# A change to a kernel

A Trainium2 kernel in raw Bass. Each change is traced through the code before it is run; then its result is given, and at the end why.

## The inputs

From the reference program:

~~~python
D_MODEL = 1024
BATCH = 1
SEQ = 256
DEPTH = 2
HEAD_DIM = 64
A_HEADS = 8
B_HEADS = 4
C_HEADS = 4
A_WIDTH = A_HEADS * HEAD_DIM
B_WIDTH = B_HEADS * HEAD_DIM
C_WIDTH = C_HEADS * HEAD_DIM
MIX_WIDTH = A_WIDTH + B_WIDTH + C_WIDTH
MOBA_BLOCK = 256
MOBA_TOPK = 3
MOBA_QCHUNK = 128
RET_CHUNK = 256
MLSTM_CHUNK = 128
PAD_MULT = 256
CONV_K = 4
RMS_EPS = 1e-6
HEAD_NORM_EPS = 1e-5
ROPE_BASE = 10000.0
SPLIT_SIZES = [A_WIDTH] * 4 + [B_WIDTH] * 4 + [C_WIDTH] * 5 + [C_HEADS, C_HEADS]
N_IN = sum(SPLIT_SIZES)
DEPTH_2 = 1
GRID_W = 64
D_MIX = D_MODEL
N_Q_HEADS = 8
N_KV_HEADS = 2
GQA_GROUP = N_Q_HEADS // N_KV_HEADS
ATTN_W = N_Q_HEADS * HEAD_DIM
KV_W = N_KV_HEADS * HEAD_DIM
LRU_W = D_MIX - ATTN_W
LRU_BLOCKS = 8
LRU_BW = LRU_W // LRU_BLOCKS
LRU_C = 8.0
CONV_W = 4
CONV_PAD_L = 2
ROPE_THETA = 10000.0
ROPE_HALF = HEAD_DIM // 2
Q_BLOCK = 128
N_EXPERTS = 32
TOP_K = 4
D_FF = D_MODEL
SWIGLU_ALPHA = 1.702
SWIGLU_LIMIT = 7.0
MOE_BLOCK = 256
NORM_EPS = 1e-5
def setup_inputs(seed=0):
    out = dict(first_inputs(seed))
    for name, value in second_inputs(seed + 1).items():
        if name != "x":
            out[name + "_2"] = value
    return out
def setup_inputs(seed=0):
    import zlib
    import numpy as np
    out = dict(_drawn_inputs(seed))
    spreads = {}
    factors = {'b_gate_2': 8.0, 'b_up_2': 24.172, 'b_down_2': 8.0}
    for name, (base, spread) in spreads.items():
        noise = np.random.default_rng([zlib.crc32(name.encode()), seed]).standard_normal(out[name].shape)
        drawn = base * np.exp(spread * noise) if base else spread * noise
        out[name] = __import__('jax').numpy.asarray(drawn.astype(out[name].dtype))
    for name, factor in factors.items():
        out[name] = (out[name] * factor).astype(out[name].dtype)
    return out
~~~

## The kernel

This version passes the check below. Parts that the changes do not touch are left out, as marked.

~~~python
from contextlib import ExitStack
import numpy as np
import concourse.bass as bass
from concourse import mybir
F32 = mybir.dt.float32
BF16 = mybir.dt.bfloat16
I32 = mybir.dt.int32
U32 = mybir.dt.uint32
ALU = mybir.AluOpType
ACT = mybir.ActivationFunctionType
AX = mybir.AxisListType.X
P = 128
D = 1024
S = 256
TC = S // P
KC = D // P
HD = 64
DEPTH = 2
# ... lines 19 to 24 left out
E = 32
TOPK = 4
T = 64
SLOTS = 6
SLOT = 4096
CAUSAL = 3 * P
# ... lines 31 to 33 left out
IN_GROUPS = [(4096, 264), (3072, 512), (0, 512), (512, 512), (3584, 512),
# ... lines 35 to 38 left out
EXPERT_LOADS = [("w_gate_2", 0), ("w_up_2", 0), ("w_gate_2", 1), ("w_up_2", 1), ("w_down_2", 0), ("w_down_2", 1)]
EXPERT_TURNS = len(EXPERT_LOADS)
TR_L, PJ_L, SC_L = 16, 18, 27
ARG_L, RES_L, POW_L = 8, 11, 3
OUT_L = 4
PJ_0, OUT_0 = 5, 2
# ... lines 45 to 52 left out
def shape_constants():
    f = np.float32
    p = np.arange(P)
    t = {}
    t["ident"] = np.eye(P, dtype=f)
    t["ones"] = np.ones((P, P), f)
    swap = (p // HD) * HD + (p % HD + HD // 2) % HD
    t["swap"] = np.eye(P, dtype=f)[:, swap]
    half = HD // 2
    theta = (1.0 / (f(10000.0) ** np.linspace(0.0, 1.0, half, dtype=f))).astype(f)
    ang = (np.arange(S, dtype=f)[None, :] * theta[p % half][:, None]).astype(f)
    sign = np.where(p % HD < half, -1.0, 1.0).astype(f)
    t["ret_cos"] = np.cos(ang).astype(f)
    t["ret_sin"] = (np.sin(ang) * sign[:, None]).astype(f)
    lg = np.log(1.0 - 2.0 ** (-5.0 - np.arange(B_HEADS, dtype=f))).astype(f)
    dec = []
    for h in range(B_HEADS):
        for m0, n0, n1 in ((0, 0, 256), (128, 128, 256)):
            diff = (np.arange(n0, n1)[None, :] - (m0 + p)[:, None]).astype(f)
            dec.append(np.where(diff >= 0, np.exp(lg[h] * np.maximum(diff, 0)), 0.0) * SCALE)
    t["decay"] = np.concatenate(dec, 1).astype(f)
    dist = [(q0 + p)[:, None] - np.arange(n)[None, :] for q0, n in ((0, 128), (128, 256))]
    dist = np.concatenate(dist, 1).astype(f)
    t["dist"] = np.where(dist >= 0, dist, 1e30).astype(f)
    t["tri"] = (p[:, None] <= p[None, :]).astype(f)
    t["before"] = (p[:, None] < p[None, :]).astype(f)
    inv = (f(10000.0) ** (-np.arange(16, dtype=f) / 16)).astype(f)
    for name, fn in (("rope_cos", np.cos), ("rope_sin", np.sin)):
# ... lines 81 to 87 left out
        t[name] = np.concatenate(cols, 1)
    t["iota64"] = np.tile(np.arange(T, dtype=f), (P, 2))
    t["iota32"] = np.tile(np.arange(E, dtype=f), (P, 1))
    t["row_head"] = np.concatenate([np.repeat((p == h).astype(f)[:, None], P, 1) for h in range(C_HEADS)], 1)
    at, pos = {}, 0
    for k, v in t.items():
        at[k] = (pos, v.shape[1])
        pos += v.shape[1]
    return np.concatenate([v.astype(f) for v in t.values()], 1), at
def build(nc, ins, out):
    consts_at = ins["consts_at"]
    ctx = ExitStack()
    with ctx:
        def sb(name, shape, dt=F32):
# ... lines 102 to 108 stand in the diff
            return const[:, a:a + n]
# ... lines 110 to 124 stand in the diff
        small = sb("small", [P, 256])
        wr = sb("wr", [P, KC, E])
        mem1 = sb("mem1", [P, 8 * S])
        mem2 = sb("mem2", [P, 4 * 260])
# ... lines 129 to 141 stand in the diff
        rotB = mem3[:, 0:4 * S].rearrange("p (c s) -> p c s", c=4)
        qkC = mem3[:, 4 * S:].rearrange("p (c s) -> p c s", c=4)
        wC = mem4[:, :].rearrange("p (h n) -> p h n", h=C_HEADS)
        sB = wC
        prob = mem5[:, 0:4 * CAUSAL].rearrange("p (h n) -> p h n", h=4)
        probT = mem5[:, 4 * CAUSAL:].rearrange("p (h n) -> p h n", h=2)
        rw = mem5[0:C_HEADS, :].rearrange("p (r n) -> p r n", r=9)
        xn_flat = xn[:, :, :].rearrange("p c d -> p (c d)")
        yBC = xn_flat[:, 0:512].rearrange("p (g d) -> p g d", d=HD)
        tmp = xn_flat[:, 512:1024].rearrange("p (g d) -> p g d", d=HD)
# ... lines 152 to 157 left out
        flat2 = lambda a: a[:, :, :].rearrange("p c n -> p (c n)")
        gate = [[four(mem1[:, 0:4 * S]), four(mem1[:, 4 * S:8 * S])], [four(flat2(vA)), four(flat2(vgB))]]
        decay2 = [agT, eg]
# ... lines 161 to 163 left out
        qk = mem4[:, 0:1280].rearrange("p (c h d) -> p c h d", c=TC, h=Q_HEADS + KV_HEADS)
# ... lines 165 to 169 left out
        ao = agT
# ... lines 171 to 173 left out
            return small[:, 136 + 8 * i:144 + 8 * i]
        top_at = sb("top_at", [P, TC, 8], U32)
        n_more, n_before = sb("n_more", [P, E], I32), sb("n_before", [P, E], I32)
        at = [0]
        def piece(*shape):
            n = int(np.prod(shape))
            a = mem2[:, at[0]:at[0] + n]
            at[0] += n
            return a if len(shape) == 1 else a.rearrange("p (c n) -> p c n", c=shape[0])
        logits, mask, expL, gates, half_gates = (piece(TC, E) for _ in range(5))
# ... lines 184 to 191 stand in the diff
        xTx, yx_sb = mem5[:, 0:512], mem5[:, 512:1024]
        gT, gTx = mem5[:, 1024:1280], mem5[:, 1280:1536]
        sel = mem5[:, 1536:1664].rearrange("p (c n) -> p c n", c=TC)
        selg = mem5[:, 1664:1920].rearrange("p (c n) -> p c n", c=TC)
        bsel = mem5[:, 1920:1984]
        bank = [ctx.enter_context(nc.psum_tensor(f"bank{i}", [P, 512], F32)) for i in range(8)]
        PJ, TR, SC = bank[0:4], bank[4:6], bank[6:8]
        LB = [bank[6], bank[7], bank[4], bank[5]]
        GB, UB, YB, XS, XTB, HTB, OB = bank[0], bank[1], bank[2], bank[3], bank[4], bank[5], bank[6:8]
# ... lines 201 to 207 stand in the diff
        xn_ready = sem("xn_ready")
        xw_ready = sem("xw_ready")
        tr_ready, tr_used = sem("tr_ready"), sem("tr_used")
        pj_ready, pj_used = sem("pj_ready"), sem("pj_used")
        sc_ready, sc_used = sem("sc_ready"), sem("sc_used")
        out_ready = sem("out_ready")
        act_arg, act_res = sem("act_arg"), sem("act_res")
        pow_arg, pow_res = sem("pow_arg"), sem("pow_res")
        probs_ready = sem("probs_ready")
        rows_ready = sem("rows_ready")
        qkC_ready, rotB_ready = sem("qkC_ready"), sem("rotB_ready")
        yC_ready, yB_ready, agT_done = sem("yC_ready"), sem("yB_ready"), sem("agT_done")
        fills = sem("fills")
        dve_step = sem("dve_step")
        ex_step = sem("ex_step")
        xc_ready, lru_w_in, lru_w_zero = sem("xc_ready"), sem("lru_w_in"), sem("lru_w_zero")
        qk_ready, lru_ready, y2_ready = sem("qk_ready"), sem("lru_ready"), sem("y2_ready")
        bias_zero, bias_in, bdown_in, wr_in = sem("bias_zero"), sem("bias_in"), sem("bdown_in"), sem("wr_in")
        mask_ready, gates_ready, count_ready = sem("mask_ready"), sem("gates_ready"), sem("count_ready")
        out_done = sem("out_done")
        ex = {n: sem("ex_" + n) for n in
              ("sel", "xs", "xs_out", "xt", "xt_out", "gu", "gc", "eg", "h", "ht", "ht_out", "y", "y_out",
               "selg", "gt", "gt_out", "o", "acc", "pe", "dve", "act", "bsel")}
# ... lines 231 to 242 left out
        def param(dst, src):
            param_loads.append((dst, src))
# ... lines 245 to 249 left out
        for name, key, pat in (("norm1_g_2", "norm1", "(c p) -> c p"), ("conv_w_2", "conv_w", "t (c p) -> (t c) p"),
                               ("conv_b_2", "conv_b", "(c p) -> c p"), ("lru_ba_2", "ba", "d (c p) -> (d c) p"),
                               ("lru_bi_2", "bi", "d (c p) -> (d c) p"), ("lru_lam_2", "lam", "d (c p) -> (d c) p"),
                               ("attn_out_g_2", "attn_g", "(c p) -> c p"), ("lru_out_g_2", "lru_g", "(c p) -> c p"),
                               ("norm2_g_2", "norm2", "(c p) -> c p")):
            src = ins[name][0].rearrange(pat, p=P)
            param(rows[COL2[key]:COL2[key] + src.shape[0], :], src)
        param(hw_all[:, :, 0, :], ins["ret_norm_w"].partition_broadcast(P))
        param(hw_all[:, :, 1, :], ins["mlstm_norm_w"].partition_broadcast(P))
        param(qkw[:, 0, :], ins["q_norm_g_2"][0].partition_broadcast(P))
        param(qkw[:, 1, :], ins["k_norm_g_2"][0].partition_broadcast(P))
# ... lines 261 to 266 stand in the diff
            sp.dma_start(x[:, :, :], ins["x"][0].rearrange("(c p) d -> p c d", p=P)).then_inc(x_in, 16)
            for dst, src in param_loads[0::2]:
                sp.dma_start(dst, src).then_inc(params_in, 16)
            sp.wait_ge(params_in, 16 * N_PARAM_LOADS)
            def load(slot, dst, src):
                sp.dma_start(dst, src).then_inc(w_in_slot[slot], 16)
            def load_cols(slot, w, c0, n):
                load(slot, ring[:, slot, 0:KC * n].rearrange("p (k n) -> p k n", n=n),
                     w[:, c0:c0 + n].rearrange("(k p) n -> p k n", p=P))
            def slot_free(turn, l):
                if turn >= SLOTS:
                    sp.wait_ge(pj_ready, l * PJ_L + (PJ_0 + 2 * (turn - SLOTS + 1)))
                elif turn in (3, 4):
                    sp.wait_ge(out_ready, l * OUT_L + (OUT_0 - 4 + turn))
                else:
                    sp.wait_ge(pj_ready, l * PJ_L + [1, 3, 5, 0, 0, 1][turn])
                sp.sem_inc(load_begun, 1)
            with sp.Fori(0, DEPTH) as l:
                w_in = ins["w_in"][bass.ds(l, 1)].rearrange("a k n -> (a k) n")
                w_out = ins["w_out"][bass.ds(l, 1)].rearrange("a k n -> (a k) n")
                for turn in range(LAYER_TURNS - 1):
                    slot_free(turn, l)
                    if turn < len(IN_GROUPS):
                        load_cols(turn % SLOTS, w_in, *IN_GROUPS[turn])
                    else:
                        load_cols(turn % SLOTS, w_out, 512 * (turn - len(IN_GROUPS)), 512)
            for turn in range(BLOCK2_TURNS):
                slot_free(turn, DEPTH)
                if turn < len(IN2_GROUPS):
# ... lines 296 to 317 stand in the diff
        @block.gpsimd
        def _(pool):
            def load(dst, src, s):
                pool.dma_start(dst, src).then_inc(s, 16)
            load(wr[:, :, :], ins["w_router_2"][0].rearrange("(k p) n -> p k n", p=P), wr_in)
            load(roww[:, :], ins["final_norm_w"].partition_broadcast(P), roww_in)
            pool.memset(vC[:, :, :, HD:HD + 1], 1.0).then_inc(fills, 1)
            minus_half = small[:, 224:256]
            pool.memset(minus_half, -0.5).then_inc(fills, 1)
            def power(n, count):
# ... lines 328 to 331 left out
            pool.wait_ge(w_in_slot[1], 16)
            load(const[:, 2 * P:], ins["consts"][:, 2 * P:], consts_in)
            with pool.Fori(1, DEPTH * POW_L) as i:
# ... lines 335 to 343 left out
            pool.wait_ge(x_ready, 2 * DEPTH + 4)
            load(roww[:, :], ins["norm2_g_2"][0].partition_broadcast(P), roww_in)
            power2(20)
            power2(4)
            pool.wait_ge(x_ready, 2 * DEPTH + 6)
            pool.memset(bias[:, :, :], 0.0).then_inc(bias_zero, 1)
            pool.wait_ge(bias_zero, 1)
            load(bias[0:E, 0, :], ins["b_gate_2"][0], bias_in)
            load(bias[0:E, 1, :], ins["b_up_2"][0], bias_in)
            load(bdown[:, :], ins["b_down_2"][0], bdown_in)
            power2(2)
            pool.wait_ge(xn_ready, DEPTH + 2)
            load(roww[:, :], ins["final_g_2"].partition_broadcast(P), roww_in)
            power2(2)
        @block.scalar
        def _(act):
            A = nc.scalar.activation
            for dst, src in param_loads[1::2]:
                act.dma_start(dst, src).then_inc(params_in, 16)
            act.dma_start(gb_all[:, :, :], ins["gate_bias"].rearrange("l (g h) -> h l g", g=2),
# ... lines 364 to 370 stand in the diff
                    i = A(unread[:, c, :], src[:, c, :], ACT.Square, accum_out=small[:, at + c:at + 1 + c])
                i.then_inc(act_res, 1)
            with act.Fori(0, DEPTH) as l:
                def unit(u):
                    act.wait_ge(pj_ready, l * PJ_L + (PJ_0 + u + 1))
                    return PJ[u % 4]
                def used(i):
                    i.then_inc(pj_used, 1)
                def arg(n):
                    act.wait_ge(act_arg, l * ARG_L + n)
# ... lines 381 to 390 left out
                squares(x_ready, 2 * l, x, xn)
# ... lines 392 to 402 left out
                for c in range(2):
                    b = unit(4 + c)
                    used(A(qkA[:, 2 * c:2 * c + 2, :], b[:, :].rearrange("p (c s) -> p c s", c=2), ACT.Copy, scale=SCALE))
                    if c == 0:
                        arg(3)
                        result(A(eg[:, :, :], qkC[:, :, :], ACT.Tanh, scale=0.5))
# ... lines 409 to 422 left out
                for c in range(TC):
                    b = unit(10 + c)
                    used(A(vA[:, c, :], b[:, :], ACT.Copy))
                softmax_exp(1)
                act.wait_ge(qkC_ready, l + 1)
                for c in range(2):
                    b = unit(12 + c)[:, :].rearrange("p (c s) -> p c s", c=2)
                    A(agT[:, 2 * c:2 * c + 2, :], b, ACT.Copy)
                    used(A(eg[:, 2 * c:2 * c + 2, :], b, ACT.Tanh, scale=0.5))
# ... lines 432 to 435 left out
                for c in range(TC):
                    b = unit(16 + c)
                    A(vgB[:, c, :], b[:, :], ACT.Copy)
                    used(A(eB[:, c, :], b[:, 256:512], ACT.Tanh, scale=0.5))
# ... lines 440 to 455 left out
            squares(x_ready, 2 * DEPTH, x, mem3[:, :].rearrange("p (c d) -> p c d", c=TC))
            squares(xw_ready, 0, xn, mem1[:, :].rearrange("p (c d) -> p c d", c=TC), 66)
# ... lines 458 to 500 left out
            for dst, src in ((sqL, gate[0][0]), (sqA, ao)):
                arg2()
                A(dst[:, :, :], src[:, :, :], ACT.Square).then_inc(act_res, 1)
            squares(x_ready, 2 * DEPTH + 4, x, xn)
# ... lines 505 to 508 left out
            act.sem_inc(ex["y_out"], 1)
            act.wait_ge(ex["xs"], 1)
            by_chunk = lambda a: a.rearrange("q (p c) -> q c p", c=4)
            as_chunks = lambda a: a.rearrange("q (c p) -> q c p", c=4)
            A(as_chunks(xs_sb), by_chunk(XS[:, :]), ACT.Copy).then_inc(ex["xs_out"], 1)
            act.wait_ge(count_ready, 2)
            with act.Fori(0, E) as e:
                first = act.value_load(n_before[0:1, bass.ds(e, 1)], min_val=0, max_val=16)
                more = act.value_load(n_more[0:1, bass.ds(e, 1)], min_val=0, max_val=3)
                with act.If(more > 0):
                    with act.Fori(0, more) as b:
                        j = first + b
                        pe_at = lambda n: act.wait_ge(ex["pe"], j * 7 + n)
                        dve_at = lambda n: act.wait_ge(ex["dve"], j * 7 + n)
                        pe_at(1)
                        A(as_chunks(xs_sb), by_chunk(XS[:, :]), ACT.Copy).then_inc(ex["act"], 1)
                        dve_at(3)
                        A(tanh_g, g_sb, ACT.Tanh, scale=SWIGLU_ALPHA / 2).then_inc(ex["act"], 1)
                        pe_at(4)
                        A(hT_sb, HTB[:, :], ACT.Copy).then_inc(ex["act"], 1)
                        pe_at(5)
                        A(yx_sb, YB[:, :], ACT.Copy).then_inc(ex["act"], 1)
                act.wait_ge(ex["gc"], e + 1)
                A(tanh_g, g_sb, ACT.Tanh, scale=SWIGLU_ALPHA / 2).then_inc(ex["eg"], 1)
                act.wait_ge(ex["xs"], e + 2)
                A(as_chunks(xs_sb), by_chunk(XS[:, :]), ACT.Copy).then_inc(ex["xs_out"], 1)
                act.wait_ge(ex["ht"], e + 1)
                A(hT_sb, HTB[:, :], ACT.Copy).then_inc(ex["ht_out"], 1)
# ... lines 537 to 543 stand in the diff
            tp = nc.tensor.transpose
            def arrived(slot, n):
                pe.wait_ge(w_in_slot[slot], n * 16)
            def slot_cols(slot, n):
                return ring[:, slot, 0:KC * n].rearrange("p (k n) -> p k n", n=n)
            def project_T(b, w, c, n=2):
                for j in range(n):
                    for k in range(KC):
                        i = mm(b[:, S * j:S * j + S], w[:, k, P * (c + j):P * (c + j + 1)], hT[:, k, :],
                               start=(k == 0), stop=(k == KC - 1))
                return i
            def project(b, w, c, n):
                for k in range(KC):
                    i = mm(b[:, 0:n], hT[:, k, P * c:P * (c + 1)], w[:, k, 0:n], start=(k == 0), stop=(k == KC - 1))
# ... lines 558 to 562 left out
            pe.sem_inc(pj_ready, PJ_0)
            pe.sem_inc(out_ready, OUT_0)
# ... lines 565 to 567 left out
            with pe.Fori(0, DEPTH) as l:
# ... lines 569 to 579 left out
                def group(g, kind):
                    slot, n = g % SLOTS, IN_GROUPS[g][1]
                    arrived(slot, l * in_loads[slot] + (g // SLOTS + 1))
                    w = slot_cols(slot, n)
# ... lines 584 to 587 left out
                def a_scores(pair):
# ... lines 589 to 591 left out
                    for j in range(2):
                        for b, r in zip(banks, (0, HD)):
# ... lines 594 to 604 left out
                def a_out(pair):
                    b = sc([14, 17, 24, 25][pair])
                    pe.wait_ge(tr_used, l * TR_L + [9, 11, 13, 16][pair])
                    for kc in range(2):
                        for j in range(2):
                            h = 2 * pair + j
                            src = probT[:, j, 0:S] if kc == 0 else probT[:, j, S:CAUSAL]
                            i = mm(b[HD * j:HD * (j + 1), P * kc:S], vA[:, kc, HD * h:HD * (h + 1)], src,
# ... lines 613 to 658 left out
                for c in range(TC):
                    b = sc(8 + c)
                    for h in range(C_HEADS):
                        o = b[:, (HD + 1) * h:(HD + 1) * (h + 1)]
                        lhs = [wC[:, h, 0:P]] if c == 0 else [wC[:, h, P:S], wC[:, h, S:CAUSAL]]
                        for s, w in enumerate(lhs):
                            i = mm(o, w, vC[:, s, h, :], start=(s == 0), stop=(s == len(lhs) - 1),
# ... lines 666 to 698 left out
                for c in range(TC):
                    for h in range(B_HEADS):
                        o = b[:, 256 * c + HD * h:256 * c + HD * (h + 1)]
                        lhs = [sB[:, h, 0:P]] if c == 0 else [sB[:, h, P:S], sB[:, h, S:CAUSAL]]
                        for s, w in enumerate(lhs):
                            i = mm(o, w, vgB[:, s, HD * h:HD * (h + 1)], start=(s == 0), stop=(s == len(lhs) - 1),
# ... lines 705 to 707 left out
                arrived(3, l * in_loads[3] + 2)
                arrived(4, l * in_loads[4] + 2)
                w = [slot_cols(3, 512), slot_cols(4, 512)]
                def out_rows(k, lhs, first=False):
                    for c in range(TC):
                        for h in range(2):
                            mm(PJ[2 * c + h][:, :], lhs[:, P * c:P * (c + 1)], w[h][:, k, :], start=first, stop=False)
                pe.wait_ge(tr_used, l * TR_L + 14)
                for k in (6, 7):
                    out_rows(k, yT[:, k - 4, :], first=(k == 6))
                pe.wait_ge(sc_used, l * SC_L + 26)
                for k in range(4):
                    out_rows(k, agT[:, k, :])
# ... lines 721 to 727 left out
                for c in range(TC):
                    for h in range(2):
# ... lines 730 to 732 left out
                        i.then_inc(out_ready, 1)
# ... lines 734 to 742 left out
            def turn_tokens(s, ready, src):
                pe.wait_ge(s, ready)
                for u in range(4):
                    b = tr2()
                    for k in (2 * u, 2 * u + 1):
                        for c in range(TC):
                            o = S * (k - 2 * u) + P * c
                            i = tp(b[:, o:o + P], src[:, c, P * k:P * (k + 1)], ident)
                    i.then_inc(tr_ready, 1)
                pe.wait_ge(tr_used, tr_n[0])
            def group2(g, kind, u):
                slot, n = g, IN2_GROUPS[g][1]
                arrived(slot, DEPTH * in_loads[slot] + 1)
                w = slot_cols(slot, n)
# ... lines 757 to 810 left out
            def attn_rows(ks, first):
                pe.wait_ge(y2_ready, 1 if first else 2)
                for n, k in enumerate(ks):
                    for c in range(TC):
                        for h in range(2):
                            i = mm(PJ[2 * c + h][:, :], yT[:, k, P * c:P * (c + 1)], w[h][:, k, :],
                                   start=(first and n == 0), stop=(not first and n == 1))
# ... lines 818 to 827 left out
            arrived(4, DEPTH * in_loads[4] + 1)
            arrived(5, DEPTH * in_loads[5] + 1)
# ... lines 830 to 834 left out
            attn_rows((1, 3), False).then_inc(out_ready, 1)
# ... lines 836 to 844 left out
            for n, (c, h) in enumerate(((0, 0), (0, 1), (1, 0), (1, 1))):
# ... lines 846 to 849 left out
                i.then_inc(out_ready, 1)
            turn_tokens(x_ready, 2 * DEPTH + 6, x)
            pe.wait_ge(wr_in, 16)
            for c in range(TC):
                for k in range(KC):
                    i = mm(PJ[0][:, E * c:E * (c + 1)], hT[:, k, P * c:P * (c + 1)], wr[:, k, :],
                           start=(k == 0), stop=(k == KC - 1), skip_group_check=True)
            i.then_inc(out_ready, 1)
            pe.wait_ge(mask_ready, 1)
            before = K("before")
            mm(PJ[1][:, 0:E], before, mask[:, 0, :], start=True, stop=True)
            mm(PJ[1][:, E:2 * E], ones, mask[:, 0, :], start=True, stop=False, skip_group_check=True)
            mm(PJ[1][:, E:2 * E], before, mask[:, 1, :], start=False, stop=True, skip_group_check=True)
            mm(PJ[1][:, 2 * E:3 * E], ones, mask[:, 0, :], start=True, stop=False, skip_group_check=True)
            mm(PJ[1][:, 2 * E:3 * E], ones, mask[:, 1, :], start=False, stop=True, skip_group_check=True).then_inc(out_ready, 1)
            pe.wait_ge(gates_ready, 1)
            b = tr2()
            for c in range(TC):
                i = tp(b[0:E, P * c:P * (c + 1)], gates[:, c, :], ident)
# ... lines 869 to 871 left out
            for c in range(TC):
                for h in range(2):
                    if (c, h) == (0, 1):
                        pe.wait_ge(gates_ready, 2)
                    i = mm(PJ[2 * c + h][:, :], gatesT[:, P * c:P * (c + 1)], bdown[:, 512 * h:512 * (h + 1)],
                           start=True, stop=True)
            i.then_inc(out_ready, 1)
            def halves(f):
                for n in range(2):
                    i = f(n, slice(T * n, T * (n + 1)))
                return i
            def gather(sel):
                for c in range(TC):
                    i = halves(lambda n, at: mm(XS[at, :], sel[:, c, :], xn[:, c, 512 * n:512 * (n + 1)],
                                                start=(c == 0), stop=(c == TC - 1), skip_group_check=True))
                return i
            def turn4(dst, src):
# ... lines 889 to 896 stand in the diff
                                                skip_group_check=True))
                return i
            def biases():
                for m, dst in enumerate((GB, UB)):
                    i = halves(lambda n, at: mm(dst[at, :], bsel[:, :], bias[:, m, 512 * n:512 * (n + 1)],
                                                start=False, stop=True, skip_group_check=True))
                return i
            def add_up(c, gT, y):
                return halves(lambda n, at: mm(OB[n][:, :], gT[at, P * c:P * (c + 1)], y[at, :], start=True, stop=True))
            def turn_gates(i=None):
                for c in range(TC):
# ... lines 908 to 978 stand in the diff
            pe.wait_ge(ex["acc"], 2 * E + 1)
            add_up(1, gT, y_sb).then_inc(ex["o"], 1)
        @block.vector
        def _(v):
            tt, ts, stt = v.tensor_tensor, v.tensor_scalar, v.scalar_tensor_tensor
            def bc(a, n):
                return a.unsqueeze(2).to_broadcast([a.shape[0], a.shape[1], n])
            v.memset(small[:, 0:32], 1.0).then_inc(dve_step, 1)
            v.wait_ge(dve_step, 1)
            v.wait_ge(tr_ready, 1)
# ... lines 989 to 991 left out
            v.sem_inc(x_ready, 2)
            with v.Fori(0, DEPTH) as l:
# ... lines 994 to 1024 left out
                st.go(v.tensor_copy(cols[:, 0:N_ROWS1], cols_all[:, bass.ds(l * N_ROWS1, N_ROWS1)]))
                st.go(v.tensor_copy(gb[:, :], gb_all[:, bass.ds(l, 1), :].rearrange("p a b -> p (a b)")))
                st.go(v.tensor_copy(hw[:, :, :], hw_all[:, bass.ds(l, 1), :, :].rearrange("p a b c -> p (a b) c")))
                st.go(v.memset(rawC[:, :, 0:3], 0.0))
                result(1)
                ts(small[:, 0:2], small[:, 64:66], 1.0 / D, RMS_EPS, ALU.mult, ALU.add).then_inc(pow_arg, 1)
# ... lines 1031 to 1034 left out
                for u in range(4):
                    b = tr(u)
                    st.go(ts(hT[:, 2 * u, :], b[:, 0:S], cols[:, 2 * u:2 * u + 1], None, ALU.mult))
                    tr_done(ts(hT[:, 2 * u + 1, :], b[:, S:512], cols[:, 2 * u + 1:2 * u + 2], None, ALU.mult))
# ... lines 1039 to 1077 left out
                gated(qkC[:, :, :], eg[:, :, :], qkC[:, :, :]).then_inc(qkC_ready, 1)
# ... lines 1079 to 1132 left out
                def a_gate(pair):
                    b = sc([14, 17, 24, 25][pair])
                    sc_done(stt(out=agT[:, pair, :], in0=b[:, 0:S], scalar=0.5, in1=agT[:, pair, :], op0=ALU.mult,
# ... lines 1136 to 1154 left out
                head_norm(hw[:, 1, :], cg[:, :, 0:256], 2, yC_ready)
# ... lines 1156 to 1159 left out
                st.do(gated(agT[:, :, :], eg[:, :, :], agT[:, :, :]))
# ... lines 1161 to 1192 left out
                st.go(gated(vgB[:, :, 256:512], eB[:, :, :], vgB[:, :, 256:512]))
# ... lines 1194 to 1196 left out
                head_norm(hw[:, 0, :], vgB[:, :, 256:512], 3, yB_ready)
                b = tr(15)
                tr_done(v.tensor_copy(yT[:, 0:2, :], b[:, :].rearrange("p (c s) -> p c s", c=2)))
                for c in range(TC):
                    for h in range(2):
                        v.wait_ge(out_ready, l * OUT_L + (OUT_0 + 2 * c + h + 1))
                        i = tt(x[:, c, 512 * h:512 * (h + 1)], x[:, c, 512 * h:512 * (h + 1)], PJ[2 * c + h][:, :], ALU.add)
                        if h:
                            i.then_inc(x_ready, 1)
                        else:
                            st.go(i)
                v.wait_ge(x_ready, 2 * l + 4)
# ... lines 1209 to 1227 left out
            def rstd(eps):
                powered(ts(small[:, 0:2], small[:, 64:66], 1.0 / D, eps, ALU.mult, ALU.add))
            def turned_tokens(scale):
                for u in range(4):
                    b = tr2()
                    if scale is None:
                        tr2_done(v.tensor_copy(hT[:, 2 * u:2 * u + 2, :], b[:, :].rearrange("p (c s) -> p c s", c=2)))
                    else:
                        st.go(ts(hT[:, 2 * u, :], b[:, 0:S], scale(2 * u), None, ALU.mult))
                        tr2_done(ts(hT[:, 2 * u + 1, :], b[:, S:512], scale(2 * u + 1), None, ALU.mult))
# ... lines 1238 to 1247 left out
            st.do(ts(small[:, 0:2], small[:, 64:66], 1.0 / D, RMS_EPS, ALU.mult, ALU.add))
# ... lines 1249 to 1256 left out
            for c in range(TC):
                i = stt(out=x[:, c, :], in0=x[:, c, :], scalar=small[:, 32 + c:33 + c], in1=roww[:, :], op0=ALU.mult,
                        op1=ALU.mult)
                i.then_inc(x_ready, 1)
# ... lines 1261 to 1400 left out
            v.sem_inc(tr_used, 1)
# ... lines 1402 to 1405 left out
            v.sem_inc(tr_used, 1)
            v.wait_ge(out_ready, OUT_0 + OUT_L * DEPTH + 1)
            for banks, at, last in ((PJ, 32, False), (LB, 34, True)):
                for n in range(4):
                    c, h = n // 2, n % 2
                    if last:
                        v.wait_ge(out_ready, OUT_0 + OUT_L * DEPTH + 2 + n)
# ... lines 1413 to 1415 left out
                    i.then_inc(x_ready, 1) if last and h else st.go(i)
                st.wait()
            v.wait_ge(x_ready, 2 * DEPTH + 6)
# ... lines 1419 to 1422 left out
            v.wait_ge(out_ready, OUT_0 + OUT_L * DEPTH + 6)
# ... lines 1424 to 1435 left out
            for k in range(TOPK):
                for c in range(TC):
                    at = top_atf[:, c, k:k + 1]
# ... lines 1439 to 1455 left out
            tt(gates, gates, bc(rsum, E), ALU.mult).then_inc(gates_ready, 1)
            v.wait_ge(gates_ready, 1)
            st.go(ts(half_gates, gates, 0.5, None, ALU.mult))
            v.wait_ge(out_ready, OUT_0 + OUT_L * DEPTH + 7)
# ... lines 1460 to 1467 left out
            v.tensor_copy(n_more[:, :], nblk).then_inc(count_ready, 1)
            tt(n_before[:, :], ncum, nblk, ALU.subtract).then_inc(count_ready, 1)
            v.sem_inc(gates_ready, 1)
            b = tr2()
            tr2_done(v.tensor_copy(gatesT, b[0:E, 0:S]))
            v.wait_ge(out_ready, OUT_0 + OUT_L * DEPTH + 8)
# ... lines 1474 to 1477 left out
            def select(at0, at1, ready):
                st2.go(ts(sel[:, 0, :], iota[:, 0:T], at0, None, ALU.is_equal))
                ts(sel[:, 1, :], iota[:, 0:T], at1, None, ALU.is_equal).then_inc(ready, 1)
# ... lines 1481 to 1500 left out
            v.sem_inc(ex["gt_out"], 1)
            v.tensor_copy(bsel[:, :], ident[:, 0:1].to_broadcast([P, T])).then_inc(ex["bsel"], 1)
            select(place[:, 0, 0:1], place[:, 1, 0:1], ex["sel"])
            v.wait_ge(ex["xt"], 1)
            v.tensor_copy(xT, XTB[:, :]).then_inc(ex["xt_out"], 1)
            st_main = st.base + st.n
            with v.Fori(0, E) as e:
                first = v.value_load(n_before[0:1, bass.ds(e, 1)], min_val=0, max_val=16)
                more = v.value_load(n_more[0:1, bass.ds(e, 1)], min_val=0, max_val=3)
# ... lines 1510 to 1512 left out
                with v.If(more > 0):
                    with v.Fori(0, more) as b:
                        j = first + b
                        st2 = Steps(v, ex_step, j * EX_STEPS + (e * PRE_STEPS + PRE_STEPS))
                        done = ex["dve"]
                        pe_at = lambda n: v.wait_ge(ex["pe"], j * 7 + n)
                        act_at = lambda n: v.wait_ge(ex["act"], j * 4 + n)
# ... lines 1520 to 1525 left out
                        v.tensor_copy(xTx, XTB[:, :]).then_inc(done, 1)
                        pe_at(3)
                        hidden(done, lambda i: i.then_inc(done, 1), lambda: (act_at(2), st2.wait()))
                        pe_at(4)
                        v.tensor_copy(gTx, XS[:, 0:S]).then_inc(done, 1)
# ... lines 1531 to 1535 left out
                v.wait_ge(ex_step, (first + more) * EX_STEPS + (e * PRE_STEPS + PRE_STEPS))
                st2 = Steps(v, dve_step, e * MAIN_STEPS + st_main)
                v.wait_ge(ex["xs"], e + 1)
                select(place[:, 0, bass.ds(e + 1, 1)], place[:, 1, bass.ds(e + 1, 1)], ex["sel"])
                for c, i in enumerate(select_gates([place[:, 0, bass.ds(e, 1)], place[:, 1, bass.ds(e, 1)]], e)):
                    i.then_inc(ex["selg"], 1) if c else st2.go(i)
                v.wait_ge(ex["gu"], e + 1)
                hidden(ex["h"], lambda i: i.then_inc(ex["gc"], 1), lambda: (v.wait_ge(ex["eg"], e + 1), st2.wait()))
                v.tensor_copy(bsel[:, :], ident[:, bass.ds(e + 1, 1)].to_broadcast([P, T])).then_inc(ex["bsel"], 1)
                v.wait_ge(ex["xt"], e + 2)
                v.tensor_copy(xT, XTB[:, :]).then_inc(ex["xt_out"], 1)
# ... lines 1547 to 1550 left out
                v.wait_ge(ex["gt"], e + 1)
                v.tensor_copy(gT, XS[:, 0:S]).then_inc(ex["gt_out"], 1)
# ... lines 1553 to 1555 left out
            v.wait_ge(ex["o"], 2 * E + 1)
            add_sums(0, ex["acc"])
            v.wait_ge(ex["o"], 2 * E + 2)
            add_sums(1, ex["acc"])
            v.wait_ge(ex["acc"], 2 * E + 2)
            v.sem_inc(x_ready, 2)
# ... lines 1562 to 1564 left out
            for c in range(TC):
                i = stt(out=xn[:, c, :], in0=x[:, c, :], scalar=small[:, 32 + c:33 + c], in1=roww[:, :], op0=ALU.mult,
                        op1=ALU.mult)
                i.then_inc(x_ready, 1)
# ... lines 1569 to 1587 left out
~~~

## The check

Each version is built for the chip and then run in the instruction-level simulator with its race detector on. The run must end, and the outputs must be finite and agree with the reference within bounds. A version can fail by a data race, a semaphore race, a deadlock, NaN or inf, wrong values, a read of memory that it has not written, or a refusal by the build. The simulator fills memory that was never written with NaN and refuses most reads of bytes that still belong to an earlier tile.

## Change 1, to the kernel above

~~~diff
--- before.py
+++ after.py
@@ -102,7 +102,12 @@
             return ctx.enter_context(nc.sbuf_tensor(name, shape, dt))
         def sem(name):
             return ctx.enter_context(nc.semaphore(name))
-        ring = sb("ring", [P, SLOTS, SLOT])
+        ring = sb("ring", [P, SLOTS + 2, SLOT])
+        def before(slot, at, shape):
+            n = int(np.prod(shape))
+            a = ring[:, SLOTS + slot, at:at + n]
+            dims = "abc"[:len(shape)]
+            return a.rearrange(f"p ({' '.join(dims)}) -> p {' '.join(dims)}", **dict(zip(dims, shape)))
         const = sb("const", [P, ins["consts"].shape[1]])
         def K(name):
             a, n = consts_at[name]
@@ -110,15 +115,15 @@
         ident, ones = K("ident"), K("ones")
         x = sb("x", [P, TC, D])
         xn = sb("xn", [P, TC, D])
-        hT = sb("hT", [P, KC, S])
+        hT = before(1, 0, (KC, S))
         yT = hT
         rows = sb("rows", [P, P])
         cols_all = sb("cols_all", [P, P])
         cols = sb("cols", [P, 32])
         gb_all = sb("gb_all", [C_HEADS, DEPTH, 2])
         gb = sb("gb", [C_HEADS, 2])
-        hw_all = sb("hw_all", [P, DEPTH, 2, 256])
-        hw = sb("hw", [P, 2, 256])
+        hw_all = before(1, 3072, (DEPTH, 2, 256))
+        hw = before(0, 3584, (2, 256))
         roww = sb("roww", [P, D])
         qkw = sb("qkw", [P, 2, HD])
         brout = sb("brout", [P, E])
@@ -129,13 +134,13 @@
         mem3 = sb("mem3", [P, 8 * S])
         mem4 = sb("mem4", [P, C_HEADS * CAUSAL])
         mem5 = sb("mem5", [P, 6 * CAUSAL])
-        vA = sb("vA", [P, TC, 512])
+        vA = before(1, 2048, (TC, 512))
         vC = sb("vC", [P, TC, C_HEADS, HD + 1])
         cg = sb("cg", [P, TC, 264])
-        vgB = sb("vgB", [P, TC, 512])
-        agT = sb("agT", [P, 4, S])
-        eg = sb("eg", [P, 4, S])
-        eB = sb("eB", [P, TC, 256])
+        vgB = before(0, 2048, (TC, 512))
+        agT = before(0, 0, (4, S))
+        eg = before(0, 1024, (4, S))
+        eB = before(0, 3072, (TC, 256))
         qkA = mem1[:, :].rearrange("p (c s) -> p c s", c=8)
         rawC = mem2[:, :].rearrange("p (c s) -> p c s", c=4)
         rawB = mem2[:, 0:4 * S].rearrange("p (c s) -> p c s", c=4)
@@ -184,8 +189,8 @@
         top, top_atf, place = piece(TC, 8), piece(TC, 8), piece(TC, E + 1)
         negL, rsum, rest = piece(TC), piece(TC), piece(TC)
         nblk, ncum = piece(E), piece(E)
-        gatesT = mem4[0:E, 0:S]
-        bdown = flat2(vA)[0:E, :]
+        gatesT = mem4[0:E, D:D + S]
+        bdown = mem4[0:E, 0:D]
         bias = const[:, free_at:free_at + 2 * D].rearrange("p (m n) -> p m n", m=2)
         xs_sb, xT, g_sb, tanh_g = (mem1[:, 512 * i:512 * (i + 1)] for i in range(4))
         u_sb, h_sb, hT_sb, y_sb = (mem3[:, 512 * i:512 * (i + 1)] for i in range(4))
@@ -201,7 +206,7 @@
         x_in, consts_in = sem("x_in"), sem("consts_in")
         ident_in = sem("ident_in")
         params_in, roww_in = sem("params_in"), sem("roww_in")
-        w_in_slot = [sem(f"w_in_slot{i}") for i in range(SLOTS)]
+        w_in_slot = [sem(f"w_in_slot{i}") for i in range(SLOTS + 2)]
         w_used = sem("w_used")
         load_begun = sem("load_begun")
         x_ready = sem("x_ready")
@@ -261,6 +266,7 @@
         param(brout[:, :], ins["b_router_2"][0].partition_broadcast(P))
         block = ctx.enter_context(nc.Block())
         in_loads = [len([t for t in range(LAYER_TURNS - 1) if t % SLOTS == s]) for s in range(SLOTS)]
+        slot_base = [DEPTH * n + 1 for n in in_loads]
         @block.sync
         def _(sp):
             sp.dma_start(const[:, 0:2 * P], ins["consts"][:, 0:2 * P]).then_inc(ident_in, 16)
@@ -296,22 +302,36 @@
                     load_cols(turn, ins["w_in_2"][0], *IN2_GROUPS[turn])
                 else:
                     load_cols(turn, ins["w_out_2"][0], 512 * (turn - len(IN2_GROUPS)), 512)
-            def load_expert(e, free):
+            def load_expert(e, free, odd):
                 for turn, (name, h) in enumerate(EXPERT_LOADS):
                     free(turn)
                     src = ins[name][0, e, 512 * h:512 * h + 512, :]
-                    load(turn, ring[:, turn, :], src.rearrange("a (p c) n -> p (a c n)", p=P))
+                    slot = turn + (SLOTS if odd and turn < 2 else 0)
+                    load(slot, ring[:, slot, :], src.rearrange("a (p c) n -> p (a c n)", p=P))
             def free_of_block2(turn):
                 if turn < 4:
                     sp.wait_ge(pj_ready, PJ_0 + DEPTH * PJ_L + [2, 4, 14, 16][turn])
                 else:
                     sp.wait_ge(out_ready, OUT_0 + OUT_L * DEPTH + turn)
-            load_expert(slice(0, 1), free_of_block2)
-            with sp.Fori(0, E - 1) as e:
-                def free_of_expert(turn):
-                    sp.wait_ge(w_used, e * EXPERT_TURNS + (turn + 1))
-                    sp.sem_inc(load_begun, 1)
-                load_expert(bass.ds(e + 1, 1), free_of_expert)
+            def free_of_layers(turn):
+                if turn == 0:
+                    sp.wait_ge(x_ready, 2 * DEPTH + 6)
+                elif turn == 1:
+                    sp.wait_ge(out_ready, OUT_0 + OUT_L * DEPTH + 6)
+                else:
+                    sp.wait_ge(w_used, turn + 1)
+            def expert_free(e, turn):
+                if turn < 2:
+                    sp.wait_ge(w_used, (e - 2) * EXPERT_TURNS + (turn + 1))
+                else:
+                    sp.wait_ge(w_used, (e - 1) * EXPERT_TURNS + (turn + 1))
+                sp.sem_inc(load_begun, 1)
+            load_expert(slice(0, 1), free_of_block2, 0)
+            load_expert(slice(1, 2), free_of_layers, 1)
+            with sp.Fori(0, E // 2 - 1) as pair:
+                for odd in range(2):
+                    e = pair * 2 + (2 + odd)
+                    load_expert(bass.ds(e, 1), lambda turn: expert_free(e, turn), odd)
             sp.wait_ge(x_ready, 2 * DEPTH + 10)
             sp.dma_start(out[0].rearrange("(c p) d -> p c d", p=P), xn[:, :, :]).then_inc(out_done, 16)
             sp.wait_ge(out_done, 16)
@@ -364,7 +384,6 @@
                           allow_slow_non_contiguous=True).then_inc(params_in, 16)
             act.wait_ge(x_in, 16)
             act.wait_ge(fills, 2)
-            hT_rows = hT[:, :, :].rearrange("p (c k) s -> p c (k s)", c=TC)
             def squares(s, ready, src, unread, at=64):
                 for c in range(TC):
                     act.wait_ge(s, ready + (c + 1))
@@ -537,7 +556,7 @@
                 act.wait_ge(w_used, e * EXPERT_TURNS + EXPERT_TURNS)
                 act.wait_ge(ex["o"], e * 2 + 2)
                 A(y_sb, YB[:, :], ACT.Copy).then_inc(ex["y_out"], 1)
-            squares(x_ready, 2 * DEPTH + 6, x, hT_rows)
+            squares(x_ready, 2 * DEPTH + 6, x, ring[:, 0, 0:2 * D].rearrange("p (c d) -> p c d", c=TC))
         @block.tensor
         def _(pe):
             mm = nc.tensor.matmul
@@ -889,8 +908,8 @@
                 for c in range(4):
                     i = tp(dst[:, P * c:P * (c + 1)], src[:, P * c:P * (c + 1)], ident)
                 return i
-            def product(dst, slot, lhs, h, done):
-                w = ring[:, slot, :].rearrange("p (c n) -> p c n", c=4)
+            def product(dst, slot, lhs, h, done, odd):
+                w = ring[:, slot + (SLOTS if odd and slot < 2 else 0), :].rearrange("p (c n) -> p c n", c=4)
                 for c in range(4):
                     i = halves(lambda n, at: mm(dst[at, :], lhs[:, c, T * h:T * (h + 1)], w[:, c, 512 * n:512 * (n + 1)],
                                                 start=(h == 0 and c == 0), stop=(done and h == 1 and c == 3),
@@ -908,71 +927,77 @@
                     i = tp(XS[:, P * c:P * (c + 1)], selg[:, c, :], ident)
                 return i
             chunked = lambda a: a.rearrange("p (c q) -> p c q", c=4)
-            slot_base = [(DEPTH * in_loads[s] + 1) for s in range(SLOTS)]
             pe.wait_ge(ex["sel"], 1)
             gather(sel).then_inc(ex["xs"], 1)
             pe.wait_ge(ex["xs_out"], 1)
             turn4(XTB, xs_sb).then_inc(ex["xt"], 1)
             pe.wait_ge(count_ready, 2)
             pe.wait_ge(bias_in, 32)
-            with pe.Fori(0, E) as e:
-                first = pe.value_load(n_before[0:1, bass.ds(e, 1)], min_val=0, max_val=16)
-                more = pe.value_load(n_more[0:1, bass.ds(e, 1)], min_val=0, max_val=3)
-                def weights(turn):
-                    arrived(turn, e + (slot_base[turn] + 1))
-                with pe.If(more > 0):
-                    with pe.Fori(0, more) as b:
-                        j = first + b
-                        up = lambda i: i.then_inc(ex["pe"], 1)
-                        act_at = lambda n: pe.wait_ge(ex["act"], j * 4 + n)
-                        dve_at = lambda n: pe.wait_ge(ex["dve"], j * 7 + n)
-                        dve_at(1)
-                        up(gather(sel))
-                        act_at(1)
-                        up(turn4(XTB, xs_sb))
-                        dve_at(2)
-                        pe.wait_ge(ex["bsel"], e + 1)
-                        for turn in range(4):
-                            weights(turn)
-                            product((GB, UB)[turn % 2], turn, chunked(xTx), turn // 2, False)
-                        up(biases())
-                        dve_at(4)
-                        turn_gates()
-                        up(turn4(HTB, h_sb))
-                        act_at(3)
-                        pe.wait_ge(ex["y_out"], e + 1)
-                        for h in range(2):
-                            weights(4 + h)
-                            i = product(YB, 4 + h, chunked(hT_sb), h, True)
-                        up(i)
-                        act_at(4)
-                        dve_at(5)
-                        up(add_up(0, gTx, yx_sb))
-                        dve_at(6)
-                        up(add_up(1, gTx, yx_sb))
-                pe.wait_ge(ex["xt_out"], e + 1)
-                pe.wait_ge(ex["bsel"], e + 1)
-                for turn in range(4):
-                    weights(turn)
-                    product((GB, UB)[turn % 2], turn, chunked(xT), turn // 2, False).then_inc(w_used, 1)
-                biases().then_inc(ex["gu"], 1)
-                pe.wait_ge(ex["sel"], e + 2)
-                gather(sel).then_inc(ex["xs"], 1)
-                pe.wait_ge(ex["y_out"], e + 1)
-                pe.wait_ge(ex["gt_out"], e + 1)
-                add_up(0, gT, y_sb).then_inc(ex["o"], 1)
-                pe.wait_ge(ex["xs_out"], e + 2)
-                turn4(XTB, xs_sb).then_inc(ex["xt"], 1)
-                pe.wait_ge(ex["h"], e + 1)
-                turn4(HTB, h_sb).then_inc(ex["ht"], 1)
-                pe.wait_ge(ex["ht_out"], e + 1)
-                for h in range(2):
-                    weights(4 + h)
-                    product(YB, 4 + h, chunked(hT_sb), h, True).then_inc(w_used, 1)
-                pe.wait_ge(ex["acc"], e * 2 + 1)
-                add_up(1, gT, y_sb).then_inc(ex["o"], 1)
-                pe.wait_ge(ex["selg"], e + 1)
-                turn_gates().then_inc(ex["gt"], 1)
+            with pe.Fori(0, E // 2) as pair:
+                for odd in range(2):
+                    e = pair * 2 + odd
+                    first = pe.value_load(n_before[0:1, bass.ds(e, 1)], min_val=0, max_val=16)
+                    more = pe.value_load(n_more[0:1, bass.ds(e, 1)], min_val=0, max_val=3)
+                    def weights(turn):
+                        if turn >= 2:
+                            arrived(turn, e + (slot_base[turn] + 1))
+                        elif odd:
+                            arrived(SLOTS + turn, pair + 1)
+                        else:
+                            arrived(turn, pair + (slot_base[turn] + 1))
+                    with pe.If(more > 0):
+                        with pe.Fori(0, more) as b:
+                            j = first + b
+                            up = lambda i: i.then_inc(ex["pe"], 1)
+                            act_at = lambda n: pe.wait_ge(ex["act"], j * 4 + n)
+                            dve_at = lambda n: pe.wait_ge(ex["dve"], j * 7 + n)
+                            dve_at(1)
+                            up(gather(sel))
+                            act_at(1)
+                            up(turn4(XTB, xs_sb))
+                            dve_at(2)
+                            pe.wait_ge(ex["bsel"], e + 1)
+                            for turn in range(4):
+                                weights(turn)
+                                product((GB, UB)[turn % 2], turn, chunked(xTx), turn // 2, False, odd)
+                            up(biases())
+                            dve_at(4)
+                            turn_gates()
+                            up(turn4(HTB, h_sb))
+                            act_at(3)
+                            pe.wait_ge(ex["y_out"], e + 1)
+                            for h in range(2):
+                                weights(4 + h)
+                                i = product(YB, 4 + h, chunked(hT_sb), h, True, odd)
+                            up(i)
+                            act_at(4)
+                            dve_at(5)
+                            up(add_up(0, gTx, yx_sb))
+                            dve_at(6)
+                            up(add_up(1, gTx, yx_sb))
+                    pe.wait_ge(ex["xt_out"], e + 1)
+                    pe.wait_ge(ex["bsel"], e + 1)
+                    for turn in range(4):
+                        weights(turn)
+                        product((GB, UB)[turn % 2], turn, chunked(xT), turn // 2, False, odd).then_inc(w_used, 1)
+                    biases().then_inc(ex["gu"], 1)
+                    pe.wait_ge(ex["sel"], e + 2)
+                    gather(sel).then_inc(ex["xs"], 1)
+                    pe.wait_ge(ex["y_out"], e + 1)
+                    pe.wait_ge(ex["gt_out"], e + 1)
+                    add_up(0, gT, y_sb).then_inc(ex["o"], 1)
+                    pe.wait_ge(ex["xs_out"], e + 2)
+                    turn4(XTB, xs_sb).then_inc(ex["xt"], 1)
+                    pe.wait_ge(ex["h"], e + 1)
+                    turn4(HTB, h_sb).then_inc(ex["ht"], 1)
+                    pe.wait_ge(ex["ht_out"], e + 1)
+                    for h in range(2):
+                        weights(4 + h)
+                        product(YB, 4 + h, chunked(hT_sb), h, True, odd).then_inc(w_used, 1)
+                    pe.wait_ge(ex["acc"], e * 2 + 1)
+                    add_up(1, gT, y_sb).then_inc(ex["o"], 1)
+                    pe.wait_ge(ex["selg"], e + 1)
+                    turn_gates().then_inc(ex["gt"], 1)
             pe.wait_ge(ex["y_out"], E + 1)
             pe.wait_ge(ex["gt_out"], E + 1)
             add_up(0, gT, y_sb).then_inc(ex["o"], 1)
~~~

### Trace

1. The hunks, in order.
 - `ring` grows from 6 to 8 slots. `before(slot, at, shape)` carves views out of slots 6 and 7.
 - hT, hw_all and vA become views of slot 7. agT, eg, vgB, eB and hw become views of slot 6.
 - gatesT moves to `mem4[0:E, D:D + S]`, and bdown moves from vA to `mem4[0:E, 0:D]`.
 - `w_in_slot` gets 8 semaphores. `slot_base` moves out to the build scope.
 - sync: expert 1 is peeled out and the loop covers pairs. Turns 0 and 1 of odd experts use slots 6 and 7, with new waits on x_ready, out_ready and w_used.
 - scalar: `hT_rows` goes, and the final `squares` dumps into ring slot 0.
 - tensor: `product` takes `odd`, and the expert loop becomes 16 pairs of two unrolled experts.

2. Space and overlap of the views.
 - Slot 6: agT 0–1024, eg 1024–2048, vgB 2048–3072, eB 3072–3584 (2*256), hw 3584–4096 (2*256).
 - Slot 7: hT 0–2048, vA 2048–3072, hw_all 3072–4096 (2*2*256).
 - Both slots are filled exactly, with no overlap. The two slots add 8192 floats per partition. The removed tensors held 2048+1024+512+1024+1024+1024+1024+512 = 8192, so growth is 0 bytes.
 - Each view is a contiguous run split by `rearrange`, so `flat2(vA)` and `flat2(vgB)` still merge. Partitions still come from dim 0 alone, as the Trainium skill's SBUF page requires.

3. Does the name `before` collide? The tensor block has `before = K("before")`, which makes the name local there. Every call of the helper is in the build scope, ahead of the engine functions. Nothing shown in the tensor block calls the helper.

4. When may slot 6 be overwritten? Expert 1, turn 0, waits `sp.wait_ge(x_ready, 2 * DEPTH + 6)`, which is 10.
 - Count of x_ready: `v.sem_inc(x_ready, 2)` gives 2, two layers give 6, the two `stt` on x give 8. The adds with `if last and h` give 9 and 10.
 - The adds at 9 and 10 read the LB banks after out_ready +2 to +5, that is, after block 2's output products.
 - Block 2 uses agT and eg as `decay2`, agT as `ao`, and vgB in `gate`. Their products feed those adds. The scalar read `A(dst, src, Square)` over `ao` produces norm statistics, and the adds take scale columns from small at 32 and 34.
 - hw and eB are seen only in the layer loop. So the visible users finish before 10. Whether an unprinted vector line uses one of these buffers as scratch in the expert phase cannot be read here.

5. When may slot 7 be overwritten? Turn 1 waits out_ready at `OUT_0 + OUT_L * DEPTH + 6`.
 - out_ready after the layers is OUT_0+8. `attn_rows((1, 3), False)` gives +1, the four LB products give +2 to +5, and the router loop gives +6 on its last matmul.
 - That loop reads `hT[:, k, P * c:P * (c + 1)]` and is the last use of hT shown. Before it, `turn_tokens` ends with `pe.wait_ge(tr_used, tr_n[0])`, so the vector writes of hT are done.
 - The Trainium skill's tensor-engine page says matmuls start and complete in program order, so +6 covers all reads of hT.
 - yT is hT and is read by `attn_rows`, which is earlier. vA had one later use, bdown, and that has moved. hw_all is copied out in the layers.
 - The late dump into hT by the final `squares` is redirected.

6. Is mem4 free for bdown? The gpsimd block loads it after x_ready 10 and after `bias_zero`.
 - Its known block 2 user is `qk = mem4[:, 0:1280]`, an input to attention, whose result reaches PJ before the adds. wC and sB belong to the layers.
 - gatesT at 1024–1280 does not meet bdown at 0–1024, and the width is 4*384 = 1536.
 - The product reads `gatesT` and `bdown` both from partition 0, 32 rows. Expert scratch printed lies in mem1, mem2, mem3 and mem5, so no later writer to mem4 is shown. The bdown_in wait is among the omitted tensor lines, which the diff does not touch.

7. Arrival counts, with B = slot_base[turn].
 - Before the experts a slot s<6 has had DEPTH*in_loads[s] layer loads and one block 2 load, which is B.
 - Even expert, turn 0: e=0 is pair 0, wait B+1, the first expert load into slot 0. e=2 waits B+2. e=30 waits B+16, and experts 0, 2, …, 30 make 16 loads.
 - Odd expert: e=1 waits `arrived(SLOTS + turn, 1)`, e=3 waits 2, e=31 waits 16. Slots 6 and 7 have no earlier DMA on those semaphores, since hw_all arrives on params_in.
 - Turns 2 to 5: wait e+B+1, with one load per expert. All agree.

8. Free counts. The tensor engine increments w_used six times per expert, in turn order.
 - Expert 1, turn 2 waits 3 and turn 5 waits 6: expert 0's use of the same slots.
 - e=2, turn 0 waits 0*6+1 = 1: expert 0 used slot 0. Turn 2 waits 6+3 = 9: expert 1 used slot 2.
 - e=3, turn 0 waits 6+1 = 7: expert 1 used slot 6.
 - Middle, e=17: turn 1 waits 15*6+2 = 92 and turn 4 waits 16*6+5 = 101. Both are the last users.
 - e=31 (pair 14, odd 1): turn 0 waits 29*6+1 = 175, turn 5 waits 30*6+6 = 186. Index 31 stays in range.

9. Could two loads share a slot semaphore in flight? The Trainium skill's DMA page warns that overlapping DMAs on one semaphore can satisfy a wait early. Each reload of a slot that an expert has used waits for a w_used value posted by the product that reads the slot, and that product waited for the preceding load; expert 0's loads wait for pj_ready or out_ready steps posted after the slot's last use in block 2. The extra-token blocks use `weights(turn)` and read the same slots earlier in tensor program order without touching w_used. So there is one load in flight per semaphore.

10. Can the sync queue block for ever? Expert 1's turn 0 needs x_ready 10 and turn 1 needs the router. Neither depends on expert loads: expert 0's six loads precede them, bdown, wr and biases come from gpsimd. Turn 2 then needs w_used 3, for which only expert 0's weights are required. Expert 1's product waits slots 6, 7, then 2, matching issue order. At e=2, turns 0 and 1 pass without delay. No cycle.

11. load_begun gets 30*6 = 180 increments in the expert loop instead of 186. No printed line waits on it, so no count breaks in what is visible.

12. Final dump: `squares` writes `ring[:, 0, 0:2 * D]`, 2048 of 4096 floats. It waits x_ready 11, posted by `v.sem_inc(x_ready, 2)` after acc 2E+2, itself after the last tensor products. Expert 30, the last load of slot 0, has arrived and been consumed.

13. The unrolled tensor body keeps its order of waits, with `e = pair * 2 + odd` giving 0…31. sel, xs, y_out, gt_out and acc counts are functions of e and agree with the unchanged scalar and vector loops. The closures `weights` and `lambda turn` run at once with the current `odd` and `e`. Two more `value_load` calls per body are a small register demand, and the Trainium skill does not say what limit applies.

14. Forecast: a pass. The riskiest new access is expert 1's DMA into slot 7 over hT, closed by the wait on out_ready +6, raised by the last router matmul. Slot 6 is closed by x_ready 10. What remains is an unprinted scratch use of a folded buffer, or of mem4 under bdown, which would first show as a data race.

Verdict before the run: it passes the check (chance of passing: 82 in 100).

### Result

The version passed the check.

## Why change 1 passed

A near version failed with a semaphore race:

~~~text
SemaphoreRace: PE (I-1934) waits for semaphore $105 w_in_slot0 >= 96, which can be met by SP (I-192) (incremented it to 96) and also by SP (I-204) (incremented it to 112): on hardware the wait may pass after either.
~~~

From that version to this one:

~~~diff
--- before.py
+++ after.py
@@ -207,5 +207,5 @@
         ident_in = sem("ident_in")
         params_in, roww_in = sem("params_in"), sem("roww_in")
-        w_in_slot = [sem(f"w_in_slot{i}") for i in range(SLOTS)]
+        w_in_slot = [sem(f"w_in_slot{i}") for i in range(SLOTS + 2)]
         w_used = sem("w_used")
         load_begun = sem("load_begun")
@@ -308,5 +308,5 @@
                     src = ins[name][0, e, 512 * h:512 * h + 512, :]
                     slot = turn + (SLOTS if odd and turn < 2 else 0)
-                    load(turn, ring[:, slot, :], src.rearrange("a (p c) n -> p (a c n)", p=P))
+                    load(slot, ring[:, slot, :], src.rearrange("a (p c) n -> p (a c n)", p=P))
             def free_of_block2(turn):
                 if turn < 4:
@@ -323,5 +323,4 @@
             def expert_free(e, turn):
                 if turn < 2:
-                    sp.wait_ge(w_in_slot[turn], (e + slot_base[turn]) * 16)
                     sp.wait_ge(w_used, (e - 2) * EXPERT_TURNS + (turn + 1))
                 else:
@@ -941,5 +940,10 @@
                     more = pe.value_load(n_more[0:1, bass.ds(e, 1)], min_val=0, max_val=3)
                     def weights(turn):
-                        arrived(turn, e + (slot_base[turn] + 1))
+                        if turn >= 2:
+                            arrived(turn, e + (slot_base[turn] + 1))
+                        elif odd:
+                            arrived(SLOTS + turn, pair + 1)
+                        else:
+                            arrived(turn, pair + (slot_base[turn] + 1))
                     with pe.If(more > 0):
                         with pe.Fori(0, more) as b:
~~~

The change is most exposed where SP runs ahead: expert 1's turn 0 waits only for `x_ready`, not for the tensor engine to use expert 0's slot 0. Two loads for turn 0 can therefore be outstanding together.

In the near version, `load(turn, ring[:, slot, :], ...)` counted both on `w_in_slot0`. The message's 96 is 6 × 16, the sixth load, so DEPTH * in_loads[0] + 1 is 5 and expert 0 waits for 6. SP (I-192) raised the semaphore to 96; SP (I-204), likely expert 1's slot 6 load, raised it to 112 with nothing ordering it after PE's wait or after the increments which that wait counted. The deciding rule is behind the message: where DMAs raise the semaphore, an increment that a `>=` wait did not count must be ordered after the wait or after the increments that it counted. The DMA page agrees, asking for one semaphore per in-flight slot.

Three edits close this: `range(SLOTS + 2)`, `load(slot, ...)`, and `weights`, whose odd branch is `arrived(SLOTS + turn, pair + 1)` and whose even branch counts by `pair`. The next increment of `w_in_slot0`, expert 2's, waits for `w_used` 1, which PE posts only after its wait for 96. Slots 6 and 7 likewise reload only after their last product.

The aliased buffers are guarded by `x_ready` 10 and the sixth `out_ready` step after the layers.

On a chip. No chip run of this version is shown, and a pass in the simulator leaves that open.

The trace in hindsight. The forecast was right. Step 9 decided it, with step 7's counts: it asked whether two loads could share a semaphore, the near version's very fault, and closed it with the `w_used` waits.

One claim is false. Step 5: "vA had one later use, bdown". `gate` also holds `four(flat2(vA))`, so after the layers vA had two later uses. The wait still covers it: block 2's adds lead to `x_ready` 10, which `turn_tokens` awaits before the router posts the sixth step.

Steps 4 and 6 rest partly on left-out vector lines about scratch use. The pass settles, for the simulator, the doubt about unprinted users of the folded buffers and of mem4, and step 13's doubt about registers.

To carry over. When extra ring slots let a DMA queue run ahead, check that each physical slot has its own semaphore, and that each next increment is ordered after the consumer's wait or after the increments which that wait counted, with wait values recounted per slot.
